# A change to a kernel

A Trainium2 kernel in raw Bass. Each change is traced through the code before it is run; then its result is given, and at the end why.

## The inputs

From the reference program:

~~~python
D_MODEL = 1024
BATCH = 1
SEQ = 512
DEPTH = 2
N_MIXERS = 4
D_FF = 2816
NORM_EPS = 1e-6
N_SUBLAYERS = 3
N_ADA = 3 * N_SUBLAYERS
POOL_WINDOWS = (2, 4, 8, 16)
POOL_GROUP = D_MODEL // len(POOL_WINDOWS)
POOL_MAX_W = max(POOL_WINDOWS)
FOX_HEADS = 16
FOX_HEAD_DIM = D_MODEL // FOX_HEADS
FOX_BLOCK = 128
S5_GROUP = 16
S5_GROUPS = D_MODEL // S5_GROUP
S5_STATE = 64
S5_DT_MIN = 1e-3
S5_DT_MAX = 1e-1
CONV_WIDTH = 3
LAYERS_PER_MIXER = tuple(len(range(m, DEPTH, N_MIXERS)) for m in range(N_MIXERS))
N_BRANCH = 4
BRANCH_WIDTH = 256
MLA_HEADS = 4
MLA_Q_LORA = 384
MLA_KV_LORA = 128
MLA_NOPE = 64
MLA_ROPE = 32
MLA_V = 64
FNET_GROUPS = 4
FNET_GROUP_DIM = 64
DIFF_HEADS = 4
DIFF_HEAD_DIM = 32
HGRN_HEADS = 4
HGRN_KEY_DIM = 64
HGRN_VAL_DIM = 64
HGRN_CHUNK = 64
D_FF_2 = -(-8 * D_MODEL // (3 * 256)) * 256
ROPE_THETA = 10000.0
Q_BLOCK = 128
EPS = 1e-6
IN_TOTAL = sum(IN_WIDTHS)
_drawn_inputs = setup_inputs
def setup_inputs(seed=0):
    out = dict(first_inputs(seed))
    for name, value in second_inputs(seed + 1).items():
        if name != "x":
            out[name + "_2"] = value
    return out
def setup_inputs(seed=0):
    import zlib
    import numpy as np
    out = dict(_drawn_inputs(seed))
    spreads = {}
    factors = {'norm_g': 3.896,
     'pool_scale': 3.194,
     'fox_q_gain': 8.0,
     'fox_k_gain': 8.0,
     'ln_mix_2': 3.004,
     'mla_g_qa_2': 8.0,
     'mla_g_kva_2': 8.0,
     'mla_g_qn_2': 8.0,
     'mla_g_kn_2': 8.0,
     'diff_g_qn_2': 8.0,
     'diff_g_kn_2': 8.0,
     'diff_g_sub_2': 33.15,
     'hgrn_g_on_2': 30.564,
     'ln_ffn_2': 4.047,
     'diff_lk2_2': 3.165}
    for name, (base, spread) in spreads.items():
        noise = np.random.default_rng([zlib.crc32(name.encode()), seed]).standard_normal(out[name].shape)
        drawn = base * np.exp(spread * noise) if base else spread * noise
        out[name] = jnp.asarray(drawn.astype(out[name].dtype))
    for name, factor in factors.items():
        out[name] = (out[name] * factor).astype(out[name].dtype)
    return out
~~~

## The kernel

This version passes the check below. Parts that the changes do not touch are left out, as marked.

~~~python
from contextlib import ExitStack
import numpy as np
import concourse.bass as bass
from concourse import mybir
F32 = mybir.dt.float32
F32R = mybir.dt.float32r
BF16 = mybir.dt.bfloat16
U8 = mybir.dt.uint8
ALU = mybir.AluOpType
ACT = mybir.ActivationFunctionType
AX = mybir.AxisListType
P = 128
S = 512
D = 1024
DC = D // P
FF = 2816
FC = FF // P
TB = S // P
LAYERS = 2
EPS = 1e-6
STAGES = 4
WORDS = 8 * P
DOWN_K = [(0, 8), (8, 8), (16, 6)]
# ... lines 24 to 29 left out
    col, at = {}, 0
# ... lines 31 to 34 left out
        col[name] = at
# ... lines 36 to 43 left out
        self.unit = 0
        self.pair = 0
        self.xchunk = 0
# ... lines 47 to 50 left out
        self.item = 0
        self.block = 0
        self.head = 0
        self.opair = 0
        self.qk = 0
        self.turn = 0
        self.split_o = 0
        self.part = 0
# ... lines 59 to 62 left out
def build(nc, A, out):
    ctx = ExitStack()
    with ctx:
        def sem(name):
            return ctx.enter_context(nc.semaphore(name))
# ... lines 68 to 78 left out
        CH = S * 4
# ... lines 80 to 89 left out
        h_hi = at("h_hi", [P, DC * S], F32R, "h")
        h_lo = at("h_lo", [P, DC * S], F32R, "h", DC * CH)
# ... lines 92 to 103 left out
        sq = at("sq", [P, 2 * S], F32, "pairs", 4 * CH)
# ... lines 105 to 114 left out
        ident, ones, blk64, blk32, rot32, rot96, mask = (
            consts[:, CONST[c]:CONST[c] + P] for c in ("ident", "ones", "blk64", "blk32", "rot32", "rot96", "mask"))
        dft = consts[:, CONST["dft"]:CONST["dft"] + 2 * P]
        negident_r = small("negident_r", 16, F32R)
        ident_bf = small("ident_bf", P, BF16)
        mask_bf = small("mask_bf", P, BF16)
# ... lines 121 to 125 left out
        nmax = small("nmax", 16)
        rsum = small("rsum", 16)
        rinv = small("rinv", 16)
# ... lines 129 to 133 left out
        eps = small("eps", 1)
        bank = [ctx.enter_context(nc.psum_tensor(f"bank{i}", [P, S], F32)) for i in range(8)]
        GATE, UP, Y, STAT, MODS = bank[0:2], bank[2:4], bank[4:6], bank[6], bank[7]
# ... lines 137 to 142 left out
        unit_done = sem("unit_done")
# ... lines 144 to 147 left out
        x_written = sem("x_written")
# ... lines 149 to 168 left out
        z_ready = sem("z_ready")
# ... lines 170 to 175 left out
        gln_ready = sem("gln_ready")
        grstd_ready = sem("grstd_ready")
        gnormed = sem("gnormed")
        score_ready = sem("score_ready")
        nmax_ready = sem("nmax_ready")
        exp_ready = sem("exp_ready")
        p_scaled = sem("p_scaled")
        turned = sem("turned")
        pt_ready = [sem("pt_ready_even"), sem("pt_ready_odd")]
        head_done = sem("head_done")
        qk_hi_ready = sem("qk_hi_ready")
# ... lines 187 to 192 stand in the diff
        cum_ready = sem("cum_ready")
        part_done = sem("part_done")
# ... lines 195 to 220 left out
        def chunk(t, i, n=1):
            if isinstance(i, int):
                return t[:, i * S:(i + n) * S]
            return t[:, bass.ds(i * S, n * S)]
# ... lines 225 to 236 left out
        def rbuf(i, rows):
            return chunk((sg, prod)[i % 4 // 2], i % 2)[0:rows]
        def wk(i, m=1):
            return work[:, i * S:(i + m) * S]
        def rk(i):
# ... lines 242 to 255 stand in the diff
            return rk((FOX_QH if kind == "q" else FOX_KH) + c % 2)
        def fox_low(kind, c):
            return rk(FOX_AT[kind] + c % 2)
        fox_cum_parts = rk(FOX_CUM + 1)
        fox_cum_high = [(wk(FOX_CUM)[0:16], fox_cum_parts[r:r + 16]) for r in (0, 64)]
        fox_cum_low = [(wk(FOX_CUM)[0:16], fox_cum_parts[0:16], fox_cum_parts[r + 32:r + 48]) for r in (0, 64)]
        o_hi = at("o_hi", [P, 8 * S], F32R, "work", 28 * CH)
        o_lo = at("o_lo", [P, 8 * S], F32R, "work", 36 * CH)
# ... lines 264 to 269 left out
        def ex(i, m=1):
            return extra[:, i * S:(i + m) * S]
# ... lines 272 to 303 left out
        def diff_attention():
            def rows(m):
# ... lines 306 to 318 left out
        LEVELS = [256, 128, 64, 32, 16, 8, 4, 2, 1, 0]
# ... lines 320 to 323 left out
        def h_scores(hp, c):
            return ex(c) if hp == 0 else (ex(4), ex(5), wk(26), wk(27))[c]
        def fox_head(h):
            r = slice((h % 2) * 64, (h % 2) * 64 + 64)
            c = h // 2
# ... lines 329 to 336 stand in the diff
                return A["ffn_w_in"][l, s], A["ffn_w_out"][l, s]
            return A["w_gate_up_2"][i - 4], A["w_down_2"][i - 4]
# ... lines 339 to 346 left out
        def _(sp):
# ... lines 348 to 357 left out
            def ada_load(m, v, back=0):
# ... lines 359 to 365 left out
                rows = A["ada_w"][n.vec // 9, k * P:(k + 1) * P]
# ... lines 367 to 483 left out
                def link(ins):
                    chain[0] += 1
                    ins.then_inc(win_ready, 1)
                    pool.wait_ge(win_ready, chain[0])
# ... lines 488 to 506 left out
        def _(act):
            n = Tally()
            def convert(rel, i=0, per=STAGES):
# ... lines 510 to 513 left out
                act.wait_ge(w_loaded[slot], 16 * (u // STAGES + 1) + 16 * (per // STAGES) * i)
                if not (isinstance(i, int) and i == 0 and u < 2):
                    act.wait_ge(unit_done, per * i + u - 1)
                nc.scalar.activation(w_hi[:, w * WORDS:(w + 1) * WORDS], stage[:, slot * WORDS:(slot + 1) * WORDS],
                                     ACT.Copy).then_inc(w_hi_ready, 1)
            def squares(d, i=0, per=0):
# ... lines 520 to 525 stand in the diff
                nc.scalar.activation(chunk(sq, d % 2), chunk(x, d + per * i), ACT.Square).then_inc(sq_ready, 1)
            def norm():
                act.wait_ge(stat_ready, n.norm + 1)
                nc.scalar.activation(rstd[:], STAT[:], ACT.Ln, scale=1.0 / D, bias=eps[:, 0:1]).then_inc(ln_ready, 1)
                act.wait_ge(ln_ready, n.norm + 1)
                nc.scalar.activation(rstd[:], rstd[:], ACT.Exp, scale=-0.5).then_inc(rstd_ready, 1)
                n.norm += 1
            def normed(shift):
                for k in range(DC):
                    e = (n.norm - 1) * DC + k
                    act.wait_ge(t_ready, e + 1)
                    nc.scalar.activation(chunk(h_hi, k), chunk(sg, k % 2), ACT.Identity,
                                         bias=shift[:, k:k + 1]).then_inc(h_hi_ready, 1)
            def ffn(i):
# ... lines 540 to 556 left out
                def step_out(j):
                    for c in range(12):
                        last = j == 1 and c == 11
# ... lines 560 to 648 left out
            def output_product(count=DC):
                for d in range(count - 1):
                    convert(d + 2)
                    squares(d)
                squares(count - 1)
                convert(count + 1)
                n.unit += count
                n.xchunk += DC
            def pool_mixer():
                act.dma_start(wk(POOL_R, 4).rearrange("p (g t) -> p g t", g=4), A["window_rc"].partition_broadcast(P)) \
                    .then_inc(rc_loaded, 16)
                for k in range(DC):
                    e = (n.norm - 1) * DC + k
                    act.wait_ge(t_ready, e + 1)
                    nc.scalar.activation(wk(POOL_H + k), chunk(sg, k % 2), ACT.Identity,
                                         bias=shift_of(1)[:, k:k + 1]).then_inc(h_hi_ready, 1)
# ... lines 665 to 675 left out
                n.unit += 4
                n.xchunk += DC
# ... lines 678 to 734 stand in the diff
                nc.scalar.activation(prod[0:16, 0:S], prod[0:16, 0:S], ACT.Exp).then_inc(gate_steps, 1)
                act.wait_ge(gate_steps, 2)
                nc.scalar.activation(prod[0:16, 0:S], prod[0:16, 0:S], ACT.Ln, bias=ones[0:16, 0:1]) \
# ... lines 738 to 770 stand in the diff
                n.square += 2 * DC
                n.block += TB * 2 * DC
                n.turn += TB * 2 * DC
                n.head += 2 * DC
                n.opair += DC
                output_product()
            def parts(dsts):
                for dst in dsts:
                    rows, cols = dst.shape
                    act.wait_ge(part_done, n.part + 1)
                    nc.scalar.activation(dst, bank[n.z % 4][0:rows, 0:cols], ACT.Copy).then_inc(z_ready, 1)
                    n.part += 1
                    n.z += 1
            def splits(srcs, oc):
                for c, src in enumerate(srcs):
                    nc.scalar.activation(chunk(o_hi, oc + c), src, ACT.Copy).then_inc(split_hi, 1)
# ... lines 787 to 832 left out
            def mix(l):
# ... lines 834 to 855 left out
                small_norms(diff_sub_norms)
                act.wait_ge(gnormed, n.item)
# ... lines 858 to 863 stand in the diff
                recurrence(0)
                recurrence(1)
# ... lines 866 to 868 left out
                def step(j):
                    for nn in range(2):
                        for c, (kind, d) in enumerate(MERGE_UNITS):
                            rel = nn * 10 + c
# ... lines 873 to 922 left out
        def _(dve):
            n = Tally()
            chain = [0]
            def link(ins):
                chain[0] += 1
                ins.then_inc(dve_chain, 1)
                dve.wait_ge(dve_chain, chain[0])
# ... lines 930 to 997 left out
            def residual(d, y, i=0, per=0):
                cd = coef[:, d + per * i:d + per * i + 1]
                nc.vector.scalar_tensor_tensor(chunk(x, d + per * i), y, cd, chunk(x, d + per * i),
                                               ALU.mult, ALU.add).then_inc(x_written, 1)
            def ffn(i, s):
# ... lines 1003 to 1035 left out
                for j in range(2):
                    for c in range(12):
                        last = j == 1 and c == 11
                        if not last:
                            convert(c + 2, j, 12)
                        if c % 3 == 2:
                            dve.wait_ge(unit_done, n.unit + 12 * j + c + 1)
                            residual(c // 3, Y[(c // 3) % 2][:], j, 4)
                        if last:
                            convert(c + 2, j, 12)
                n.unit += 3 * DC
            def converts(count):
# ... lines 1048 to 1060 stand in the diff
                q = n.square
                rows = it["rows"]
                if q >= 2:
                    dve.wait_ge(gsum_done, q - 1)
                nc.vector.tensor_tensor(chunk(sq, q % 2)[0:rows], it["srcs"][a][0:rows], it["srcs"][a][0:rows],
                                        ALU.mult).then_inc(gsq_ready, 1)
# ... lines 1067 to 1083 left out
                            ins = nc.vector.scalar_tensor_tensor(dst[0:it["rows"]], src[0:it["rows"]],
                                                                 gn[0:it["rows"]], r, ALU.mult, ALU.mult)
# ... lines 1086 to 1093 left out
            def attention(at_):
                heads, causal = at_["heads"], at_["causal"]
                mp = len(heads[0]["maps"])
                def width(b):
                    return (b + 1) * P if causal else S
                def maxima(h):
                    for a in range(mp):
                        for b in range(TB):
                            e = n.block + (h * mp + a) * TB + b
                            col = (h % 2) * 8 + a * 4 + b
                            dve.wait_ge(score_ready, e + 1)
                            nc.vector.tensor_reduce(nmax[:, col:col + 1], bank[b][:, 0:width(b)], AX.X, ALU.max,
                                                    negate=True).then_inc(nmax_ready, 1)
# ... lines 1107 to 1196 left out
                    link(nc.vector.tensor_tensor(t, bank[4 + n.rot % 2][0:r["rows"], :], r["sin"], ALU.mult))
# ... lines 1198 to 1376 left out
            def fox(s):
                def low_weights(kind, c):
                    convert(fox_unit[kind, c] + 2)
                def squared(kind, c):
                    q = 2 * c + (kind == "k")
                    dve.wait_ge(z_ready, fox_unit[kind, c] + 1)
                    if q >= 2:
                        dve.wait_ge(gsum_done, q - 1)
                    src = fox_raw(kind, c)
                    nc.vector.tensor_tensor(chunk(sq, q % 2), src, src, ALU.mult).then_inc(gsq_ready, 1)
                def normed(kind, c):
                    item = 2 * c + (kind == "k")
                    dve.wait_ge(grstd_ready, item + 1)
                    gn = sgain[:, 0:1] if kind == "q" else vec[:, VEC["fox_k"]:VEC["fox_k"] + 1]
                    nc.vector.scalar_tensor_tensor(fox_raw(kind, c), fox_raw(kind, c), gn, rbuf(item, P), ALU.mult,
                                                   ALU.mult).then_inc(gnormed, 1)
                def low(src, hi, lo):
                    dve.wait_ge(qk_hi_ready, n.qk + 1)
                    nc.vector.tensor_tensor(lo, src, hi.bitcast(F32), ALU.subtract).then_inc(qk_ready, 1)
# ... lines 1396 to 1429 stand in the diff
                dve.wait_ge(z_ready, 1)
                f, cum = wk(FOX_F)[0:16], wk(FOX_CUM)[0:16]
                link(nc.vector.tensor_scalar(f, f, vec[0:16, VEC["fox_b"]:VEC["fox_b"] + 1], None, ALU.add))
                link(nc.vector.tensor_scalar(prod[0:16, S:2 * S], f, -1.0, None, ALU.mult))
                nc.vector.tensor_tensor(prod[0:16, 0:S], f, prod[0:16, S:2 * S], ALU.min).then_inc(gate_steps, 1)
                low_weights("q", 0)
                squared("q", 0)
                dve.wait_ge(gate_steps, 3)
                link(nc.vector.scalar_tensor_tensor(f, f, 0.0, prod[0:16, 0:S], ALU.min, ALU.subtract))
# ... lines 1439 to 1478 stand in the diff
                n.square += 2 * DC
                n.block += TB * 2 * DC
                n.turn += TB * 2 * DC
# ... lines 1482 to 1488 stand in the diff
            link(nc.vector.tensor_copy(ident_bf[:], ident))
            link(nc.vector.tensor_copy(hmask[:], wk(40, 2)))
            link(nc.vector.memset(negident_r[:].bitcast(F32), 0.0))
            for r in (0, 32, 64, 96):
                link(nc.vector.tensor_scalar(negident_r[r:r + 16, :], ident[r:r + 16, r:r + 16], -1.0, None, ALU.mult))
            nc.vector.tensor_copy(mask_bf[:], mask).then_inc(consts_set, 1)
            logits = vec[:, VEC["lb"]:VEC["lb"] + 8].rearrange("p (a l c) -> p a l c", a=2, l=2)
            big = lbw[:, 0:4].rearrange("p (a c) -> p a c", a=2)
            first = lbw[:, 4:8].rearrange("p (a c) -> p a c", a=2)
# ... lines 1498 to 1539 left out
        def _(pe):
            n = Tally()
            def products(dst, rel, ks, hi, lo, first, last, i=0, per=STAGES, cols=P, col=0, more=False):
                u = n.unit + rel
                w = u % 2
                pe.wait_ge(w_lo_ready, per * i + u + 1)
                for a, k in enumerate(ks):
                    at_ = w * WORDS + a * cols + col
                    wh, wl = w_hi[:, at_:at_ + P], w_lo[:, at_:at_ + P]
                    nc.tensor.matmul(dst, wh, chunk(hi, k), start=first and a == 0, stop=False)
                    nc.tensor.matmul(dst, wh, chunk(lo, k), start=False, stop=False)
                    ins = nc.tensor.matmul(dst, wl, chunk(hi, k), start=False, stop=last and a == len(ks) - 1)
                if not more:
                    ins.then_inc(unit_done, 1)
# ... lines 1554 to 1678 left out
                    def turn(kc):
                        t = n.turn + 4 * h + kc
                        if t >= 2:
                            pe.wait_ge(pt_ready[t % 2], t // 2)
                        for b in range(kc if causal else 0, TB):
                            ins = nc.tensor.transpose(bank[4 + t % 2][:, b * P:(b + 1) * P],
                                                      at_["p"](h, 0)[:, b * S + kc * P:b * S + (kc + 1) * P], ident)
                        ins.then_inc(turned, 1)
                    def weigh(kc):
                        t = n.turn + 4 * h + kc
                        lo = kc * P if causal else 0
                        pe.wait_ge(pt_ready[t % 2], t // 2 + 1)
                        ins = nc.tensor.matmul(ob[rows:rows + 64, lo:S], heads[h]["v"][kc], at_["pt"](kc)[:, lo:S],
                                               start=kc == 0, stop=kc == TB - 1)
                        if kc == TB - 1:
                            ins.then_inc(head_done, 1)
# ... lines 1695 to 1710 left out
            def output_product(hi, lo, ready, count):
                for d in range(DC):
                    if d >= 2:
                        pe.wait_ge(x_written, n.xchunk + d - 1)
                    if d == 0:
                        for k in range(DC):
                            pe.wait_ge(ready, count + k + 1)
                            products(Y[0][:], 0, (k,), hi, lo, k == 0, k == DC - 1, col=k * P, more=k < DC - 1)
                    else:
                        products(Y[d % 2][:], d, range(DC), hi, lo, True, True)
                n.unit += DC
# ... lines 1722 to 1738 left out
                    nc.tensor.matmul(bank[4 + n.rot % 2][0:r["rows"], :], r["rot"], xc, start=True, stop=True) \
# ... lines 1740 to 1780 left out
            def mix(l):
# ... lines 1782 to 1844 left out
                def step(j):
                    for nn in range(2):
                        for c, (kind, d) in enumerate(MERGE_UNITS):
                            rel = nn * 10 + c
# ... lines 1849 to 1853 left out
                            else:
                                if isinstance(j, int) and j == 0 and rel == 1:
                                    pe.wait_ge(split_ready, n.split)
                                    pe.wait_ge(o_ready, n.opair)
                                if not (isinstance(j, int) and j == 0 and n.merge + nn * DC + d == 0):
                                    pe.wait_ge(gated_ready, 16 * j + n.merge + nn * DC + d)
                                for m in range(4):
                                    ks = (4 * j + 2 * nn, 4 * j + 2 * nn + 1)
                                    products(bank[4 + m][:], rel, ks, o_hi, o_lo, True, True, j, 20, cols=4 * P,
                                             col=m * P, more=m < 3)
                looped(pe, 2, step)
                n.unit += 40
# ... lines 1866 to 1964 stand in the diff
                n.square += 2 * DC
                n.block += TB * 2 * DC
                n.turn += TB * 2 * DC
# ... lines 1968 to 1974 stand in the diff
                if d >= 4:
                    pe.wait_ge(x_written, d - 3)
                for t in range(TB):
                    ins = nc.tensor.transpose(bank[d % 4][:, t * P:(t + 1) * P],
                                              xin[:, t * D + d * P:t * D + (d + 1) * P], ident)
# ... lines 1980 to 2015 left out
        for kind in ("ffn0", ("pool", "fox")[l], "ffn1"):
# ... lines 2017 to 2061 left out
    first = (i % 32) < 16
# ... lines 2063 to 2069 left out
    scale = (i[:, None] // 64 == i[None] // 64) / np.sqrt(64.0 * S)
# ... lines 2071 to 2086 left out
def kernel(**inputs):
# ... lines 2088 to 2094 left out
    A = {name: nc.dram_tensor(f"in_{name}", a.shape, mybir.dt.from_np(a.dtype), kind="ExternalInput").ap()
# ... lines 2096 to 2100 left out
~~~

## The check

Each version is built for the chip and then run in the instruction-level simulator with its race detector on. The run must end, and the outputs must be finite and agree with the reference within bounds. A version can fail by a data race, a semaphore race, a deadlock, NaN or inf, wrong values, a read of memory that it has not written, or a refusal by the build. The simulator fills memory that was never written with NaN and refuses most reads of bytes that still belong to an earlier tile.

## Change 1, to the kernel above

~~~diff
--- before.py
+++ after.py
@@ -187,6 +187,9 @@
         qk_ready = sem("qk_ready")
         o_hi_ready = sem("o_hi_ready")
         o_ready = sem("o_ready")
+        fox_turned = sem("fox_turned")
+        fox_pt_act = sem("fox_pt_act")
+        fox_pt_dve = sem("fox_pt_dve")
         gate_steps = sem("gate_steps")
         v_turned = sem("v_turned")
         v_ready = sem("v_ready")
@@ -242,14 +245,33 @@
             return work_r[:, i * S:(i + 1) * S]
         POOL_H, POOL_W, POOL_R, POOL_P = 0, 8, 24, 28
         POOL_Y = bank[4:6] + bank[0:4] + bank[6:8]
-        FOX_Q, FOX_QH, FOX_K, FOX_KH, FOX_V, FOX_P, FOX_T, FOX_F, FOX_CUM = 0, 2, 4, 6, 8, 10, 18, 22, 23
+        FOX_Q, FOX_QH, FOX_K, FOX_KH, FOX_V, FOX_P, FOX_F, FOX_CUM = 0, 2, 4, 6, 8, 10, 18, 19
         fox_order = [("f", 0), ("q", 0), ("k", 0), ("v", 0), ("q", 1)]
         for pair_ in range(DC - 1):
             fox_order += [("k", pair_ + 1), ("v", pair_ + 1)] + ([("q", pair_ + 2)] if pair_ + 2 < DC else [])
         fox_unit = {what: rel for rel, what in enumerate(fox_order)}
         FOX_AT = {"q": FOX_Q, "k": FOX_K, "v": FOX_V}
-        def fox_bank(rel):
-            return bank[6 + (rel % 2 if rel < 5 else 0)]
+        def fox_bank(kind, c):
+            return bank[3 if kind != "f" and c % 2 == (kind == "k") else 6]
+        FOX_BLOCKS = [(1, 0), (3, 1), (2, 0), (2, 1), (0, 0), (0, 1), (3, 0), (1, 1)]
+        def fox_scores(b, r):
+            if b == 3:
+                return bank[4 * r][:]
+            if b == 1:
+                return bank[2][:, r * 256:r * 256 + 256]
+            return bank[1 + 4 * r][:, 0:3 * P] if b == 2 else bank[1 + 4 * r][:, 3 * P:S]
+        def fox_turns(kc, r):
+            if kc == 0:
+                return bank[4 * r][:]
+            if kc == 2:
+                return bank[2][:, r * 256:r * 256 + 256]
+            return bank[1 + 4 * r][:, 0:3 * P] if kc == 1 else bank[1 + 4 * r][:, 3 * P:S]
+        def fox_pt(kc, r):
+            if kc == 2:
+                return ex(2)[:, r * 256:r * 256 + 256]
+            if kc == 0:
+                return ex(3 * r)
+            return ex(1 + 3 * r)[:, 0:3 * P] if kc == 1 else ex(1 + 3 * r)[:, 3 * P:S]
         def fox_raw(kind, c):
             return wk(FOX_AT[kind] + c % 2)
         def fox_high(kind, c):
@@ -329,8 +351,6 @@
             v = [fox_raw("v", c)[:, t * P + (h % 2) * 64:t * P + (h % 2) * 64 + 64] for t in range(TB)]
             return dict(q=(fox_high("q", c)[r], fox_low("q", c)[r]), k=(fox_high("k", c)[r], fox_low("k", c)[r]),
                         v=v, p=wk(FOX_P + 4 * (h % 2), 4))
-        def fox_pt(kc):
-            return wk(FOX_T + kc)
         def ffn_weights(i):
             if i < 4:
                 l, s = i // 2, i % 2
@@ -520,6 +540,8 @@
                 if n.norm == N_NORMS:
                     return
                 e = n.xchunk + d
+                if d + per * i == DC - 1:
+                    nc.scalar.preload_act_table_set("natural_log_exp_and_others")
                 act.wait_ge(x_written, per * i + e + 1)
                 if d + per * i >= 2:
                     act.wait_ge(ss_added, (DC - 1) * (n.xchunk // DC) + d + per * i - 1)
@@ -678,57 +700,55 @@
             def fox():
                 def evict(kind, c):
                     rel = fox_unit[kind, c]
+                    act.wait_ge(unit_done, n.unit + rel + 1)
+                    if kind != "f" and c >= 2:
+                        if kind == "v":
+                            act.wait_ge(head_done, 2 * c - 2)
+                        else:
+                            act.wait_ge(score_ready, 8 * (c - 1))
+                    rows = 16 if kind == "f" else P
+                    dst = wk(FOX_F) if kind == "f" else fox_raw(kind, c)
+                    nc.scalar.activation(dst[0:rows], fox_bank(kind, c)[0:rows, :], ACT.Copy).then_inc(z_ready, 1)
                     convert(rel + 2)
-                    act.wait_ge(unit_done, n.unit + rel + 1)
-                    if kind == "f":
-                        nc.scalar.activation(wk(FOX_F)[0:16], fox_bank(rel)[0:16, :], ACT.Copy).then_inc(z_ready, 1)
-                        return
-                    if kind == "q" and c >= 2:
-                        act.wait_ge(score_ready, TB * (2 * c - 2))
-                    if kind == "k" and c >= 2:
-                        act.wait_ge(score_ready, TB * (2 * c - 2))
-                    if kind == "v" and c >= 2:
-                        act.wait_ge(head_done, 2 * c - 2)
-                    nc.scalar.activation(fox_raw(kind, c), fox_bank(rel)[:], ACT.Copy).then_inc(z_ready, 1)
                 def inverse_root(kind, c):
                     item = 2 * c + (kind == "k")
                     act.wait_ge(gsum_done, item + 1)
                     if item >= 4:
                         act.wait_ge(gnormed, item - 3)
                     r = rbuf(item, P)
-                    nc.scalar.activation(r, bank[3][:], ACT.Ln, scale=1.0 / 64, bias=eps[:, 0:1]).then_inc(gln_ready, 1)
+                    nc.scalar.activation(r, fox_bank(kind, c)[:], ACT.Ln, scale=1.0 / 64, bias=eps[:, 0:1]) \
+                        .then_inc(gln_ready, 1)
                     act.wait_ge(gln_ready, item + 1)
                     nc.scalar.activation(r, r, ACT.Exp, scale=-0.5).then_inc(grstd_ready, 1)
                 def high(kind, c):
                     act.wait_ge(gnormed, 2 * c + (kind == "k") + 1)
                     if c >= 2:
-                        act.wait_ge(score_ready, TB * (2 * c - 2))
+                        act.wait_ge(score_ready, 8 * (c - 1))
                     nc.scalar.activation(fox_high(kind, c), fox_raw(kind, c), ACT.Copy).then_inc(qk_hi_ready, 1)
                 def turned_v(c):
                     act.wait_ge(v_turned, c + 1)
-                    nc.scalar.activation(fox_raw("v", c), bank[3][:], ACT.Copy).then_inc(v_ready, 1)
-                def exps(h):
-                    if h >= 2:
-                        act.wait_ge(turned, 4 * (h - 1))
-                    for b in range(TB):
-                        e = h * TB + b
+                    nc.scalar.activation(fox_raw("v", c), fox_bank("v", c)[:], ACT.Copy).then_inc(v_ready, 1)
+                def exps(c):
+                    if c:
+                        act.wait_ge(fox_turned, 5 * c)
+                    for i, (b, r) in enumerate(FOX_BLOCKS):
                         width = (b + 1) * P
-                        col = (h % 2) * 8 + b
-                        act.wait_ge(nmax_ready, e + 1)
-                        nc.scalar.activation(fox_head(h)["p"][:, b * S:b * S + width], bank[e % 3][:, 0:width], ACT.Exp,
+                        col = r * 4 + b
+                        act.wait_ge(nmax_ready, 8 * c + i + 1)
+                        nc.scalar.activation(wk(FOX_P + 4 * r, 4)[:, b * S:b * S + width], fox_scores(b, r), ACT.Exp,
                                              bias=nmax[:, col:col + 1],
                                              accum_out=rsum[:, col:col + 1]).then_inc(exp_ready, 1)
-                def copies(h):
-                    for kc in (0, 2):
-                        t = 4 * h + kc
-                        act.wait_ge(turned, t + 1)
-                        if h:
-                            act.wait_ge(head_done, h)
-                        nc.scalar.activation(fox_pt(kc)[:, kc * P:S], bank[4 + t % 2][:, kc * P:S], ACT.Copy) \
-                            .then_inc(pt_ready[0], 1)
-                    if h % 2:
-                        act.wait_ge(head_done, h + 1)
-                        nc.scalar.activation(chunk(o_hi, h // 2), bank[7][:], ACT.Copy).then_inc(o_hi_ready, 1)
+                def copies(c):
+                    if c:
+                        act.wait_ge(head_done, 2 * c)
+                    for r in range(2):
+                        act.wait_ge(fox_turned, 5 * c + r + 1)
+                        nc.scalar.activation(fox_pt(0, r), fox_turns(0, r), ACT.Copy).then_inc(fox_pt_act, 1)
+                    act.wait_ge(fox_turned, 5 * c + 5)
+                    nc.scalar.activation(ex(2), bank[2][:], ACT.Copy).then_inc(fox_pt_act, 1)
+                def split_out(c):
+                    act.wait_ge(head_done, 2 * c + 2)
+                    nc.scalar.activation(chunk(o_hi, c), bank[7][:], ACT.Copy).then_inc(o_hi_ready, 1)
                 evict("f", 0)
                 evict("q", 0)
                 act.wait_ge(gate_steps, 1)
@@ -738,33 +758,34 @@
                     .then_inc(gate_steps, 1)
                 evict("k", 0)
                 inverse_root("q", 0)
-                evict("v", 0)
                 inverse_root("k", 0)
-                turned_v(0)
                 high("q", 0)
                 for cum in fox_cum_high:
                     split_high(cum_ready, 1, *cum)
+                evict("v", 0)
                 high("k", 0)
                 evict("q", 1)
-                exps(0)
-                inverse_root("q", 1)
+                turned_v(0)
                 for c in range(DC):
-                    exps(2 * c + 1)
-                    if c + 1 < DC:
+                    more = c + 1 < DC
+                    if more:
+                        inverse_root("q", c + 1)
+                    exps(c)
+                    if more:
+                        high("q", c + 1)
                         evict("k", c + 1)
-                    copies(2 * c)
-                    if c + 1 < DC:
-                        high("q", c + 1)
                         inverse_root("k", c + 1)
+                        high("k", c + 1)
+                        if c + 2 == DC:
+                            copies(c)
                         evict("v", c + 1)
-                        turned_v(c + 1)
-                        high("k", c + 1)
-                        exps(2 * c + 2)
+                    if c + 2 != DC:
+                        copies(c)
                     if c + 2 < DC:
                         evict("q", c + 2)
-                    copies(2 * c + 1)
-                    if c + 2 < DC:
-                        inverse_root("q", c + 2)
+                    if more:
+                        turned_v(c + 1)
+                    split_out(c)
                 n.unit += len(fox_order)
                 n.z += len(fox_order)
                 n.item += 2 * DC
@@ -858,6 +879,7 @@
                 splits([wk(DIFF_O + c) for c in range(2)], 4)
                 project([(wk(c), P) for c in range(4)])
                 project([(wk(c), P) for c in range(4, 10)], ACT.Sigmoid)
+                nc.scalar.preload_act_table_set("natural_log_exp_and_others")
                 act.wait_ge(f_ready, l + 1)
                 nc.scalar.activation(wk(H_F, 4), wk(H_F, 4), ACT.Ln).then_inc(lnf_ready, 1)
                 parts([token_rows(H_V, t) for t in range(TB)])
@@ -1048,13 +1070,13 @@
                 for c in range(count):
                     convert(c + 2)
                 n.unit += count
-            def output_product():
+            def output_product(dsts=[Y[d % 2] for d in range(DC)]):
                 for d in range(DC - 1):
                     convert(d + 2)
                     dve.wait_ge(unit_done, n.unit + d + 1)
-                    residual(d, Y[d % 2][:])
+                    residual(d, dsts[d][:])
                 dve.wait_ge(unit_done, n.unit + DC)
-                residual(DC - 1, Y[(DC - 1) % 2][:])
+                residual(DC - 1, dsts[DC - 1][:])
                 convert(DC + 1)
                 n.unit += DC
             def square(it, a):
@@ -1396,34 +1418,30 @@
                     n.qk += 1
                 def low_of(kind, c):
                     low(fox_raw(kind, c), fox_high(kind, c), fox_low(kind, c))
-                def maxima(h):
-                    for b in range(TB):
-                        e = h * TB + b
-                        col = (h % 2) * 8 + b
-                        dve.wait_ge(score_ready, e + 1)
-                        nc.vector.tensor_reduce(nmax[:, col:col + 1], bank[e % 3][:, 0:(b + 1) * P], AX.X, ALU.max,
-                                                negate=True).then_inc(nmax_ready, 1)
-                def normalise(h):
-                    col = (h % 2) * 8
-                    dve.wait_ge(exp_ready, (h + 1) * TB)
-                    link(nc.vector.reciprocal(rinv[:, col:col + 4], rsum[:, col:col + 4]))
-                    for b in range(TB):
-                        p = fox_head(h)["p"][:, b * S:b * S + (b + 1) * P]
-                        nc.vector.tensor_scalar(p, p, rinv[:, col + b:col + b + 1], None, ALU.mult) \
-                            .then_inc(p_scaled, 1)
-                def copies(h):
-                    for kc in (1, 3):
-                        t = 4 * h + kc
-                        dve.wait_ge(turned, t + 1)
-                        if h:
-                            dve.wait_ge(head_done, h)
-                        nc.vector.tensor_copy(fox_pt(kc)[:, kc * P:S], bank[4 + t % 2][:, kc * P:S]) \
-                            .then_inc(pt_ready[1], 1)
-                    if h % 2:
-                        c = h // 2
-                        dve.wait_ge(o_hi_ready, c + 1)
-                        nc.vector.tensor_tensor(chunk(o_lo, c), bank[7][:], chunk(o_hi, c).bitcast(F32),
-                                                ALU.subtract).then_inc(o_ready, 1)
+                def maxima(c, first, last):
+                    for i, (b, r) in enumerate(FOX_BLOCKS):
+                        if first <= i < last:
+                            col = r * 4 + b
+                            dve.wait_ge(score_ready, 8 * c + i + 1)
+                            nc.vector.tensor_reduce(nmax[:, col:col + 1], fox_scores(b, r), AX.X, ALU.max,
+                                                    negate=True).then_inc(nmax_ready, 1)
+                def normalise(c):
+                    dve.wait_ge(exp_ready, 8 * c + 8)
+                    link(nc.vector.reciprocal(rinv[:, 0:8], rsum[:, 0:8]))
+                    for b, r in FOX_BLOCKS:
+                        p = wk(FOX_P + 4 * r, 4)[:, b * S:b * S + (b + 1) * P]
+                        col = r * 4 + b
+                        nc.vector.tensor_scalar(p, p, rinv[:, col:col + 1], None, ALU.mult).then_inc(p_scaled, 1)
+                def copies(c):
+                    if c:
+                        dve.wait_ge(head_done, 2 * c)
+                    for r in range(2):
+                        dve.wait_ge(fox_turned, 5 * c + r + 3)
+                        nc.vector.tensor_copy(ex(1 + 3 * r), bank[1 + 4 * r][:]).then_inc(fox_pt_dve, 1)
+                def split_out(c):
+                    dve.wait_ge(o_hi_ready, c + 1)
+                    nc.vector.tensor_tensor(chunk(o_lo, c), bank[7][:], chunk(o_hi, c).bitcast(F32),
+                                            ALU.subtract).then_inc(o_ready, 1)
                 link(nc.vector.tensor_scalar(sgain[:, 0:1], vec[:, VEC["fox_q"]:VEC["fox_q"] + 1], 64.0 ** -0.5, None,
                                              ALU.mult))
                 low_weights("f", 0)
@@ -1439,40 +1457,40 @@
                 link(nc.vector.memset(prod[0:16, S:2 * S], 1.0))
                 link(nc.vector.memset(fox_cum_parts.bitcast(F32), 0.0))
                 nc.vector.tensor_tensor_scan(cum, prod[0:16, S:2 * S], f, 0.0, ALU.mult, ALU.add).then_inc(cum_ready, 1)
+                squared("k", 0)
                 low_weights("k", 0)
-                squared("k", 0)
                 normed("q", 0)
-                low_weights("v", 0)
                 normed("k", 0)
                 low_of("q", 0)
                 for cum in fox_cum_low:
                     low(*cum)
+                low_weights("v", 0)
                 low_of("k", 0)
+                squared("q", 1)
                 low_weights("q", 1)
-                squared("q", 1)
-                maxima(0)
-                normed("q", 1)
                 for c in range(DC):
-                    normalise(2 * c)
-                    maxima(2 * c + 1)
-                    if c + 1 < DC:
+                    more = c + 1 < DC
+                    maxima(c, 0, 2)
+                    if more:
+                        normed("q", c + 1)
+                    maxima(c, 2, 8)
+                    if more:
+                        squared("k", c + 1)
+                    normalise(c)
+                    if more:
                         low_weights("k", c + 1)
-                        squared("k", c + 1)
-                    copies(2 * c)
-                    if c + 1 < DC:
                         low_of("q", c + 1)
                         normed("k", c + 1)
+                        low_of("k", c + 1)
+                        if c + 2 == DC:
+                            copies(c)
                         low_weights("v", c + 1)
-                        low_of("k", c + 1)
-                    normalise(2 * c + 1)
-                    if c + 1 < DC:
-                        maxima(2 * c + 2)
+                    if c + 2 != DC:
+                        copies(c)
                     if c + 2 < DC:
+                        squared("q", c + 2)
                         low_weights("q", c + 2)
-                        squared("q", c + 2)
-                    copies(2 * c + 1)
-                    if c + 2 < DC:
-                        normed("q", c + 2)
+                    split_out(c)
                 n.unit += len(fox_order)
                 n.z += len(fox_order)
                 n.item += 2 * DC
@@ -1482,7 +1500,7 @@
                 n.head += 2 * DC
                 n.opair += DC
                 coefficients(s)
-                output_product()
+                output_product([bank[3], bank[6]] + [Y[d % 2] for d in range(2, DC)])
             link(nc.vector.memset(zero[:], 0.0))
             link(nc.vector.memset(eps[:], EPS))
             dve.wait_ge(consts_loaded, 48)
@@ -1866,99 +1884,109 @@
                 n.merge += 32
                 output_product(m_hi, m_lo, m_ready, DC * l)
             def fox():
-                def unit(kind, c):
-                    rel = fox_unit[kind, c]
-                    pe.wait_ge(z_ready, rel - 1 if rel < 5 else rel)
-                    products(fox_bank(rel)[:], rel, range(DC), h_hi, h_lo, True, True)
+                def unit(kind, c, k0=0, k1=DC):
+                    if k0 == 0:
+                        if kind == "k":
+                            pe.wait_ge(v_ready, c) if c else pe.wait_ge(z_ready, 1)
+                        elif kind == "v":
+                            pe.wait_ge(gln_ready, 2 * c + 1)
+                        else:
+                            pe.wait_ge(gln_ready, 2 * c)
+                    products(fox_bank(kind, c)[:], fox_unit[kind, c], range(k0, k1), h_hi, h_lo, k0 == 0, k1 == DC,
+                             col=k0 * P, more=k1 < DC)
                 def stat(kind, c):
                     item = 2 * c + (kind == "k")
                     pe.wait_ge(gsq_ready, item + 1)
-                    if item:
-                        pe.wait_ge(gln_ready, item)
-                    if kind == "q" and c:
-                        pe.wait_ge(v_ready, c)
-                    nc.tensor.matmul(bank[3][:], blk64, chunk(sq, item % 2), start=True, stop=True) \
+                    nc.tensor.matmul(fox_bank(kind, c)[:], blk64, chunk(sq, item % 2), start=True, stop=True) \
                         .then_inc(gsum_done, 1)
                 def turn_v(c):
                     pe.wait_ge(z_ready, fox_unit["v", c] + 1)
-                    pe.wait_ge(gln_ready, 2 * c + 2)
                     for t in range(TB):
-                        ins = nc.tensor.transpose(bank[3][:, t * P:(t + 1) * P], fox_raw("v", c)[:, t * P:(t + 1) * P],
-                                                  ident)
+                        ins = nc.tensor.transpose(fox_bank("v", c)[:, t * P:(t + 1) * P],
+                                                  fox_raw("v", c)[:, t * P:(t + 1) * P], ident)
                     ins.then_inc(v_turned, 1)
-                def scores(h):
-                    if h % 2 == 0:
-                        pe.wait_ge(qk_ready, 4 + h)
-                    head = fox_head(h)
-                    for b in range(TB):
-                        e = h * TB + b
-                        width = (b + 1) * P
-                        if e >= 3:
-                            pe.wait_ge(exp_ready, e - 2)
-                        q_hi, q_lo = (part[:, b * P:(b + 1) * P] for part in head["q"])
-                        k_hi, k_lo = (part[:, 0:width] for part in head["k"])
-                        dst = bank[e % 3][:, 0:width]
-                        nc.tensor.matmul(dst, q_hi, k_hi, start=True, stop=False)
-                        nc.tensor.matmul(dst, q_hi, k_lo, start=False, stop=False)
-                        nc.tensor.matmul(dst, q_lo, k_hi, start=False, stop=False)
-                        r = h % 2 * 64
-                        minus = negident_r[r:r + 48, h:h + 1].to_broadcast([48, P])
-                        nc.tensor.matmul(dst, minus, fox_cum_parts[r:r + 48, 0:width], start=False, stop=False)
-                        nc.tensor.matmul(bank[e % 3][:, b * P:width], ident_bf[:], mask_bf[:], start=False, stop=True) \
-                            .then_inc(score_ready, 1)
-                def outputs(h):
-                    pe.wait_ge(p_scaled, (h + 1) * TB)
-                    head = fox_head(h)
-                    rows = (h % 2) * 64
-                    c = h // 2
-                    def turn(kc):
-                        t = 4 * h + kc
-                        if t >= 2:
-                            pe.wait_ge(pt_ready[t % 2], t // 2)
-                        for b in range(kc, TB):
-                            ins = nc.tensor.transpose(bank[4 + t % 2][:, b * P:(b + 1) * P],
-                                                      head["p"][:, b * S + kc * P:b * S + (kc + 1) * P], ident)
-                        ins.then_inc(turned, 1)
-                    def weigh(kc):
-                        t = 4 * h + kc
-                        pe.wait_ge(pt_ready[t % 2], t // 2 + 1)
-                        ins = nc.tensor.matmul(bank[7][rows:rows + 64, kc * P:S], head["v"][kc],
-                                               fox_pt(kc)[:, kc * P:S], start=kc == 0, stop=kc == TB - 1)
-                        if kc == TB - 1:
-                            ins.then_inc(head_done, 1)
-                    if h % 2 == 0:
-                        pe.wait_ge(v_ready, c + 1)
-                        if c:
-                            pe.wait_ge(o_ready, c)
-                    turn(0)
-                    for kc in range(1, TB):
-                        turn(kc)
-                        weigh(kc - 1)
-                    weigh(TB - 1)
-                first_pair([bank[6][:], bank[7][:]], (16, P))
-                unit("k", 0)
+                def scores(c):
+                    pe.wait_ge(qk_ready, 4 + 2 * c)
+                    def term(b, r, t):
+                        dst, width = fox_scores(b, r), (b + 1) * P
+                        at_ = slice(r * 64, r * 64 + 64)
+                        q_hi, q_lo = (part[at_, b * P:(b + 1) * P] for part in (fox_high("q", c), fox_low("q", c)))
+                        k_hi, k_lo = (part[at_, 0:width] for part in (fox_high("k", c), fox_low("k", c)))
+                        if t == 0:
+                            nc.tensor.matmul(dst, q_hi, k_hi, start=True, stop=False)
+                        elif t == 1:
+                            nc.tensor.matmul(dst, q_hi, k_lo, start=False, stop=False)
+                        elif t == 2:
+                            nc.tensor.matmul(dst, q_lo, k_hi, start=False, stop=False)
+                        elif t == 3:
+                            h = 2 * c + r
+                            minus = negident_r[r * 64:r * 64 + 48, h:h + 1].to_broadcast([48, P])
+                            nc.tensor.matmul(dst, minus, fox_cum_parts[r * 64:r * 64 + 48, 0:width], start=False,
+                                             stop=False)
+                        else:
+                            nc.tensor.matmul(dst[:, b * P:width], ident_bf[:], mask_bf[:], start=False, stop=True) \
+                                .then_inc(score_ready, 1)
+                    for i in range(0, 8, 2):
+                        if i == 6:
+                            pe.wait_ge(score_ready, 8 * c + 1)
+                        for t in range(5):
+                            for b, r in FOX_BLOCKS[i:i + 2]:
+                                term(b, r, t)
+                def turns(c):
+                    pe.wait_ge(p_scaled, 8 * c + 8)
+                    for kcs in ((0,), (1, 3), (2,)):
+                        for r in range(2):
+                            for kc in kcs:
+                                for b in range(kc, TB):
+                                    p = wk(FOX_P + 4 * r + b)[:, kc * P:(kc + 1) * P]
+                                    ins = nc.tensor.transpose(fox_turns(kc, r)[:, (b - kc) * P:(b - kc + 1) * P], p,
+                                                              ident)
+                            if kcs != (2,) or r:
+                                ins.then_inc(fox_turned, 1)
+                def weigh(c):
+                    pe.wait_ge(v_ready, c + 1)
+                    if c:
+                        pe.wait_ge(o_ready, c)
+                    for kc in (0, 1, 3, 2):
+                        for r in range(2):
+                            if kc == 1:
+                                pe.wait_ge(fox_pt_dve, 2 * c + r + 1)
+                            elif kc != 3:
+                                pe.wait_ge(fox_pt_act, 3 * c + (3 if kc else r + 1))
+                            rows = slice(r * 64, r * 64 + 64)
+                            v = fox_raw("v", c)[:, kc * P + r * 64:kc * P + r * 64 + 64]
+                            ins = nc.tensor.matmul(bank[7][rows, kc * P:S], v, fox_pt(kc, r), start=kc == 0,
+                                                   stop=kc == 2)
+                            if kc == 2:
+                                ins.then_inc(head_done, 1)
+                first_pair([fox_bank("f", 0)[:], fox_bank("q", 0)[:]], (16, P))
+                unit("k", 0, 0, 5)
                 stat("q", 0)
-                unit("v", 0)
+                unit("k", 0, 5)
+                unit("v", 0, 0, 5)
                 stat("k", 0)
+                unit("v", 0, 5)
+                unit("q", 1)
                 turn_v(0)
-                unit("q", 1)
-                scores(0)
                 stat("q", 1)
-                for c in range(DC):
-                    scores(2 * c + 1)
-                    if c + 1 < DC:
-                        unit("k", c + 1)
-                    outputs(2 * c)
-                    if c + 1 < DC:
-                        stat("k", c + 1)
-                        unit("v", c + 1)
-                        turn_v(c + 1)
-                        scores(2 * c + 2)
+                for c in range(DC - 1):
+                    scores(c)
+                    unit("k", c + 1)
+                    unit("v", c + 1, 0, 5)
+                    stat("k", c + 1)
                     if c + 2 < DC:
-                        unit("q", c + 2)
-                    outputs(2 * c + 1)
+                        unit("v", c + 1, 5)
+                        unit("q", c + 2, 0, 4)
+                        turns(c)
+                        unit("q", c + 2, 4)
+                    else:
+                        turns(c)
+                        unit("v", c + 1, 5)
+                    turn_v(c + 1)
+                    weigh(c)
                     if c + 2 < DC:
                         stat("q", c + 2)
+                scores(DC - 1)
                 n.unit += len(fox_order)
                 n.z += len(fox_order)
                 n.item += 2 * DC
@@ -1968,7 +1996,22 @@
                 n.head += 2 * DC
                 n.opair += DC
                 n.qk += 2 * DC + 2
-                output_product(o_hi, o_lo, o_ready, 0)
+                early = (bank[3], bank[6])
+                pe.wait_ge(v_ready, DC)
+                for d in range(2):
+                    for k in range(DC - 1):
+                        pe.wait_ge(o_ready, k + 1)
+                        products(early[d][:], d, (k,), o_hi, o_lo, k == 0, False, col=k * P, more=True)
+                turns(DC - 1)
+                weigh(DC - 1)
+                pe.wait_ge(o_ready, DC)
+                for d in range(2):
+                    products(early[d][:], d, (DC - 1,), o_hi, o_lo, False, True, col=(DC - 1) * P)
+                for d in range(2, DC):
+                    if d >= 4:
+                        pe.wait_ge(x_written, n.xchunk + d - 1)
+                    products(Y[d % 2][:], d, range(DC), o_hi, o_lo, True, True)
+                n.unit += DC
             pe.wait_ge(consts_loaded, 48)
             pe.wait_ge(x_loaded, 16)
             for d in range(DC):
~~~

### Trace

1. Hunks in order.
   - Three semaphores are added: `fox_turned`, `fox_pt_act`, `fox_pt_dve`.
   - `FOX_T` goes; `FOX_F` and `FOX_CUM` become work chunks 18 and 19. New maps: `fox_bank` (banks 3, 6), `fox_scores` and `fox_turns` (banks 0, 1, 2, 4, 5), `fox_pt` (`ex(0)` to `ex(4)`). The old `fox_pt` goes.
   - `squares` and `mix` gain `preload_act_table_set`.
   - ACT `fox`: evict, exps, copies and split_out now work per pair of heads.
   - DVE `output_product` takes destinations; DVE `fox` works per pair.
   - PE `fox`: split units, pairwise scores, turns and weigh; the output product starts early in banks 3 and 6.

2. Projection banks. `c % 2 == (kind == "k")` gives f:6, q0:3, k0:6, v0:3, q1:6, k1:3, v1:6, q2:3.
   - k0 waits `z_ready` 1, the read of f in bank 6.
   - v0 waits `gln_ready` 1, the read of q0's statistic in bank 3.
   - q1 waits `gln_ready` 2, k1 waits `v_ready` 1, v1 waits `gln_ready` 3 and q2 waits `gln_ready` 4.
   - Each statistic follows `gsq_ready`, whose producer waited for the eviction. Every reuse has its reader ahead of it.

3. Could the start-up deadlock? k0's first five parts need no statistic. `stat("q", 0)` needs DVE's `squared("q", 0)`, issued before the `gate_steps` 3 wait. ACT's evict of k0 follows its two gate steps. DVE's `squared("k", 0)` needs `z_ready` 3 from that evict. The `qk_hi_ready` producers run q, two cum parts, evict v0, k; the consumers run q, two cum parts, `low_weights("v", 0)`, k. `evict` converts `rel + 2` after unit `rel` is done, exactly what `convert` waits for. Start-up runs through.

4. Loop trips.
   - c=0: `scores(0)` waits `qk_ready` 4, made by q, two cum parts and k. ACT's `inverse_root("q", 1)` precedes `exps(0)`, so DVE's `normed("q", 1)` between maxima 2 and 3 is fed. `normalise` waits `exp_ready` 8 and gives `p_scaled` 8. `turns(0)` increments `fox_turned` 2 + 2 + 1 = 5.
   - c=3: `exps(3)` waits `fox_turned` 15, so P, `rsum` and `rinv` of pair 2 are consumed. Copies wait `head_done` 6, so `ex` is free.
   - c=6: ACT and DVE copy before handling v7, as PE turns before `unit("v", 7, 5)`.
   - c=7: `scores(7)`, early products, turns, weigh. Units 25 and 26 have been converted by the k7 and v7 steps. Bank 6 is free after `v_ready` 8.
   
   Inside `fox` no cycle appears.

5. Transposed P coverage. kc=1 fills columns 0:384 and kc=3 fills 384:512 of bank 1+4r, so the whole-bank copy reads written bytes. kc=2 fills two 256-column halves of bank 2, incremented only after r=1. `weigh` starts with kc=0 over all 512 columns and stops with kc=2. The two heads lie in different quadrants of bank 7, so one head's start does not clear the other's bits. Values here are sound.

6. Score banks. Block (0,0) is written at bank 1 columns 384:512 while DVE may be reducing (2,0), columns 0:384 of bank 1, released by its own `score_ready`. No line makes PE wait for that reader. The Trainium skill's PSUM page says two engines touching one bank and quadrant at the same time collide even on disjoint columns. The bytes do not overlap, so this is a hazard open on some schedules, and one the checker might judge by bytes only. The wait at `i == 6` orders just the two row tiles in bank 2, not this pair.

7. Preload calls: the set name is one the Trainium skill's ScalarE page lists. `squares` already compares `d + per * i >= 2`, so an expression in a test is no novelty. Apart from `h_scores`, what else may occupy `extra` is in lines left out.

8. Removed code takes increments with it. The old fox `outputs` held `ins.then_inc(turned, 1)`, four per head, 16 heads: 64. The old ACT copies held `.then_inc(pt_ready[0], 1)`, two per head: 32; DVE's held 32 on `pt_ready[1]`. The new code increments `fox_turned`, `fox_pt_act` and `fox_pt_dve` instead. Who else accounts for `turned` and `pt_ready`? The generic attention: `t = n.turn + 4 * h + kc`, then `pe.wait_ge(pt_ready[t % 2], t // 2)` and `ins.then_inc(turned, 1)`.

9. Is `n.turn` still advanced by fox? The lines `n.turn += TB * 2 * DC` stand after fox on ACT, DVE and PE, outside the hunks (the DVE hunk ends at old line 1478, the next begins at 1482). So `n.turn` rises by 4·2·8 = 64 with no matching increments. The other tallies still agree: `score_ready`, `exp_ready` and `p_scaled` 64, `head_done` 16, `o_ready` 8.

10. Does an attention run after fox? Fox waits with absolute counts, such as `score_ready` 8c+1 and `o_ready` k+1 from 0, whereas `mix` uses `n.opair` and attention uses `n.block`. `ffn_weights` takes indices below 4 from the first model and `i - 4` from the second. So `mix` with its attention follows fox. At h=0, kc=0, t=64: PE waits `pt_ready[0]` ≥ 32, but it is 0.

11. Could something else raise it? `pt_ready` counts copies of transposed blocks, whose source PE has not yet written, as PE is stopped before the first transpose. The attention copy lines on ACT and DVE are left out, but even four heads at two even copies each give 8 for one attention. The 32 earlier increments came only from the deleted fox copies, so PE stays there and the other engines stall behind it.

12. Weighing: step 6 is a possible bank conflict, met earlier but dependent on timing and on how the checker treats disjoint columns. Steps 8 to 11 are certain on every schedule: the tally claims 64 turns that fox no longer signals. The forecast is a hang in the first attention of `mix` after fox.

Verdict before the run: it deadlocks (chance of passing: 6 in 100).

### Result

The version failed with a data race.

~~~text
PsumBankConflict: PSUM bank conflict (core 0): PE WRITE(bank2) and the earlier DVE READ(bank2) both use PSUM bank 2, partitions 0-31, and nothing orders them: the earlier instruction is DVE instruction #804 and engine PE is only synchronized with DVE instructions through #802.
Prior Instruction I-7072 : DVE TensorReduce wait:S[score_ready]>=1 out=[dt.float32@nmax_77_set+1:[[16, 128], [1, 1]]] in=[dt.float32@bank2_set:[[512, 128], [1, 256]]] op=AluOpType.max axis=AxisListType.X negate=True  update:S[nmax_ready]++1
Current Instruction I-13582 :  PE Matmult out=[dt.float32@bank2_set+256:[[512, 128], [1, 256]]] in=[dt.float32r@work_r_55_set+1444864:[[22528, 64], [1, 256]], dt.float32r@work_r_55_set+1442944:[[22528, 64], [1, 128]]] start_tensor_calc=True stop_tensor_calc=False tile_size=(64, 128) tile_position=(64, 0) 
~~~

## Trying a fix

The message sets PE's write of bank 2, columns 256:512, at tile_position (64, 0), against DVE's reduce of columns 0:256, which waited `score_ready` 1. In `FOX_BLOCKS` these are (1, 1), last, and (1, 0), first. The added `pe.wait_ge(score_ready, 8 * c + 1)` counts PE's own increment: it orders the row tiles, not the readers; PE is synchronized through DVE #802, the read is #804. Step 6 saw the same slip only in bank 1: (0, 0) beside (2, 0); bank 5 repeats it. One `exp_ready` wait for four exps before `i == 4` covers the first four blocks, and through `nmax_ready` their maxima. Steps 8 to 11 stand: `n.turn` still claims fox's removed turns on three engines, so those lines go.

~~~diff
--- before.py
+++ after.py
@@ -792,5 +792,4 @@
                 n.square += 2 * DC
                 n.block += TB * 2 * DC
-                n.turn += TB * 2 * DC
                 n.head += 2 * DC
                 n.opair += DC
@@ -1497,5 +1496,4 @@
                 n.square += 2 * DC
                 n.block += TB * 2 * DC
-                n.turn += TB * 2 * DC
                 n.head += 2 * DC
                 n.opair += DC
@@ -1928,6 +1926,6 @@
                                 .then_inc(score_ready, 1)
                     for i in range(0, 8, 2):
-                        if i == 6:
-                            pe.wait_ge(score_ready, 8 * c + 1)
+                        if i == 4:
+                            pe.wait_ge(exp_ready, 8 * c + 4)
                         for t in range(5):
                             for b, r in FOX_BLOCKS[i:i + 2]:
@@ -1993,5 +1991,4 @@
                 n.square += 2 * DC
                 n.block += TB * 2 * DC
-                n.turn += TB * 2 * DC
                 n.head += 2 * DC
                 n.opair += DC
~~~

Every second block in banks 1, 5 and 2 now follows both readers of the first. The new wait adds no cycle: `stat("q", c + 1)` precedes `scores(c)`, so DVE's `normed` and ACT's first four exps can finish. Without the `n.turn` lines the later attention starts from zero, matching its semaphores. What remains is another use of `extra`, or of `turn`, in left-out lines; passing is likelier than not. Chance of passing: 77 in 100.

The patched version passed the check.

The run confirms that the patched program is ordered and finishes; it was not run on a chip. The patch cures the fault, since PE now waits for the readers. It gives up overlap: the last four blocks start only after four exps, (3, 0) too, though bank 0 holds no other block. No run tested the bank 1 and bank 5 cover or the `n.turn` lines alone, and no run showed the predicted hang. The cut of the `n.turn` lines also rests on left-out lines, those that call an attention after `fox`.

## Why change 1 failed

The deciding rule is from the Trainium skill's PSUM page: accesses by two engines to one bank and 32-partition quadrant need an order, disjoint columns included. Before the change `bank[e % 3]` held one block at a time, and `pe.wait_ge(exp_ready, e - 2)` held PE back until its readers were done. By that page an overlap on trn2 raises `PSUM_COLLISION`, and colliding reads mostly return wrong data.

The trace in hindsight. Step 6 held the kind of fault, but in bank 1 alone. It took the pair (2, 0) and (0, 0), then passed over bank 2 with the true remark that the wait "orders just the two row tiles in bank 2, not this pair", never asking whether that wait covers the reads of (1, 0). It supposed the checker might judge "by bytes only", though the skill page it cited counts disjoint columns.

Step 12 set the hazard aside as "dependent on timing", but what the check reported was a missing order, met in fox before any later attention. The verdict of a deadlock thus named the wrong failure.

The second fault, of steps 8 to 11, is well reasoned: `n.turn` grows by 64 with no matching `turned` or `pt_ready` increments. No run showed it, since the race stopped the failing version first and the patched version deletes `n.turn += TB * 2 * DC` on ACT, DVE and PE.

To carry over. When a change packs several blocks into one PSUM bank, list for each access the other engines' accesses to the same bank and 32-partition quadrant, reads against reads included, and find the wait that orders each pair. A wait on an increment that the writing engine makes itself adds no order after a reader on another engine.
